# A change to a kernel

A Trainium2 kernel in Tile. Each change is traced through the code before it is run; then its result is given, and at the end why.

## The inputs

From the reference program:

~~~python
D_MODEL = 1024
BATCH = 1
SEQ = 512
DEPTH = 1
N_HEADS = 4
HEAD_DIM = D_MODEL // 8
MIX_W = N_HEADS * HEAD_DIM
N_BRANCH = 3
CHUNK = 64
GLA_RANK = 16
GLA_TAU = 16
CONV_K = 4
D_FF = 4 * D_MODEL
EPS = 1e-6
kernel_name = 'hybrid_mlstm_gla_gdn_block'
_first_inputs = setup_inputs
_narrow_inputs = setup_inputs
~~~

The reference program's inputs, by name, type and shape:

~~~text
x: float32 [1, 512, 1024]
w_in: float32 [1, 1024, 9248]
b_if: float32 [1, 8]
w_gla_lr: float32 [1, 16, 512]
b_gla: float32 [1, 512]
conv_gdn: float32 [1, 4, 1536]
a_log: float32 [1, 4]
dt_bias: float32 [1, 4]
g_norm_mix: float32 [1, 1024]
g_norm_mlp: float32 [1, 1024]
g_head_mlstm: float32 [1, 512]
g_head_gla: float32 [1, 512]
g_head_gdn: float32 [1, 512]
w_up: float32 [1, 3, 512, 1024]
w_out: float32 [1, 1024, 1024]
w_mlp_in: float32 [1, 1024, 4096]
w_mlp_out: float32 [1, 4096, 1024]
g_final: float32 [1024]
~~~

## The kernel

This version passes the check below.

~~~python
from contextlib import ExitStack
import concourse.bass as bass
import concourse.tile as tile
from concourse import mybir
from concourse._compat import with_exitstack
F32 = mybir.dt.float32
F32R = mybir.dt.float32r
I32 = mybir.dt.int32
U8 = mybir.dt.uint8
AF = mybir.ActivationFunctionType
ALU = mybir.AluOpType
P = 128
D = 1024
S = 512
H = 4
NC = 4
MW = 512
DFF = 4096
EPS = 1e-6
NEG = -1.0e30
NSLOT = 47
SLOTN = 516
NTMP = 5
NWARM = 10
C_ID, C_M0, C_M1, C_SGN, C_LV, C_N = 0, 128, 256, 384, 385, 449
P_GMIX, P_GMLP, P_GM, P_GL, P_GD, P_BGLA, P_CONV, P_BIAS, P_ALOG, P_N = 0, 8, 16, 20, 24, 28, 32, 80, 81, 82
T_DK, T_DV, T_DQ, T_MQ, T_MK, T_LQ, T_LK, T_GATE = 0, 2, 4, 6, 8, 10, 12, 14
G_DZ, G_MV, G_MO, G_LV, G_LR = 0, 1, 2, 3, 4
class Stream:
    def __init__(self):
        self.t = 0.0
        self.done = {}
        self.sides = []
    def cost(self, us):
        self.t += us
    def mark(self, key, lat=2.0):
        self.done[key] = self.t + lat
    def add(self, gen):
        self.sides.append([gen, 0.0, None])
    def poll(self):
        again = True
        while again:
            again = False
            for sd in list(self.sides):
                gen, ready, need = sd
                if need is not None:
                    if not all(k in self.done for k in need):
                        continue
                    ready = sd[1] = max(ready, max(self.done[k] for k in need))
                    sd[2] = None
                if ready > self.t:
                    continue
                try:
                    y = next(gen)
                except StopIteration:
                    self.sides.remove(sd)
                    continue
                if isinstance(y, tuple):
                    sd[2] = y
                else:
                    sd[1] = self.t + y
                again = True
                break
    def drain(self, key):
        while key not in self.done:
            self.t += 0.5
            self.poll()
            assert self.sides or key in self.done, key
        self.t = max(self.t, self.done[key])
@with_exitstack
def hybrid_block(ctx, tc, xT, w_cm, w_tm, w_sc, w_up, w_out, w_mi, w_mo, w_lr, prm, cst, g_fin, out, dbg=None):
    nc = tc.nc
    cp = ctx.enter_context(tc.tile_pool(name="cp", bufs=1))
    wp = ctx.enter_context(tc.tile_pool(name="wp", bufs=3))
    sp = ctx.enter_context(tc.tile_pool(name="sp", bufs=NSLOT))
    ep = ctx.enter_context(tc.tile_pool(name="ep", bufs=1))
    tp = ctx.enter_context(tc.tile_pool(name="tp", bufs=2))
    gp = ctx.enter_context(tc.tile_pool(name="gp", bufs=4, space=bass.MemoryType.PSUM))
    mp = ctx.enter_context(tc.tile_pool(name="mp", bufs=4, space=bass.MemoryType.PSUM))
    st = Stream()
    ctx.enter_context(tc.manual_schedule(engines={mybir.EngineType.PE}))
    def slot(name, dt=F32, n=S):
        return sp.tile([P, SLOTN], dt, name=name, tag="s")[:, :n]
    def tmp(name, dt=F32):
        return ep.tile([P, S], dt, name=name, tag="e", bufs=NTMP)
    def gps(name):
        return gp.tile([P, 512], F32, name=name, tag="g")
    def mps(name):
        return mp.tile([P, 512], F32, name=name, tag="m")
    def small(name, n, dt=F32, bufs=4):
        return tp.tile([P, n], dt, name=name, tag=f"t{n}", bufs=bufs)
    def h4(t):
        return t.rearrange("p (a b) -> p a b", a=4)
    def bc(col, n=P):
        return col.unsqueeze(2).broadcast_to([col.shape[0], col.shape[1], n])
    def blk(i, w=P):
        return slice(i * w, (i + 1) * w)
    def mm(o, a, b, start=True, stop=True):
        nc.tensor.matmul(o, a, b, start=start, stop=stop)
        st.cost(max(0.056, o.shape[-1] / 600.0))
    def tr(o, a, idn=None):
        nc.tensor.transpose(o, a, ident if idn is None else idn)
        st.cost(max(0.056, o.shape[-1] / 1200.0))
    def mm3(ps, ah, al, bh, bl, first, last):
        nc.tensor.matmul(ps, al, bh, start=first, stop=False)
        nc.tensor.matmul(ps, ah, bl, start=False, stop=False)
        nc.tensor.matmul(ps, ah, bh, start=False, stop=last)
        st.cost(3 * max(0.109, ps.shape[-1] / 2360.0))
    def rsqrt(o, v, n):
        i = small("rs_i", n, I32)
        t = small("rs_t", n)
        y = i.bitcast(F32)
        nc.vector.tensor_single_scalar(i, v.bitcast(I32), 1, op=ALU.logical_shift_right)
        nc.vector.tensor_scalar(i, i, -1.0, float(0x5F3759DF), op0=ALU.mult, op1=ALU.add)
        for k in range(3):
            nc.vector.tensor_mul(t, y, y)
            nc.vector.scalar_tensor_tensor(t, t, -0.5, v, op0=ALU.mult, op1=ALU.mult)
            nc.vector.scalar_tensor_tensor(o if k == 2 else y, t, 1.5, y, op0=ALU.add, op1=ALU.mult)
    def behind(*engines):
        es = ExitStack()
        for g in engines:
            last = next((i for i in reversed(nc.cur_bb.bb.instructions) if i.engine == g.engine), None)
            if last is not None:
                es.enter_context(tc.issue_after(last))
        return es
    cs = cp.tile([P, C_N], F32, name="cs")
    pr = cp.tile([P, P_N], F32, name="pr")
    nc.gpsimd.dma_start(pr, prm)
    nc.gpsimd.dma_start(cs[:, :C_LV], cst[:, :C_LV])
    ident = cs[:, C_ID:C_ID + P]
    ones = cp.tile([P, 1], F32, name="ones")
    nc.vector.memset(ones, 1.0)
    xh = cp.tile([P, 8, S], F32R, name="uh", tag="uh")
    xl = cp.tile([P, 8, S], F32R, name="ul", tag="ul")
    xk, vh, vl = [], [], []
    onem = slot("onem", n=P)
    nc.vector.memset(onem, 1.0)
    def token_sums(pss, sums):
        for t in range(4):
            mm(pss[:, t:t + 1], sums[:, blk(t)], ones)
    pss = mps("pss")
    rc = cp.tile([P, 4], F32, name="rc")
    for i in range(NWARM):
        mm(pss[:, P:2 * P], onem, onem)
    def gen_u():
        acc = slot("xacc")
        for k in range(8):
            yield (f"x{k}",)
            sq = tmp(f"xsq{k}") if k else acc
            nc.scalar.activation(sq, xk[k], AF.Square)
            if k:
                nc.gpsimd.tensor_add(acc, acc, sq)
        yield 4.45
        token_sums(pss, acc)
        v = small("v4", 4)
        nc.vector.tensor_scalar(v, pss[:, :4], 1.0 / D, EPS, op0=ALU.mult, op1=ALU.add)
        rsqrt(rc, v, 4)
        for t in range(4):
            nc.gpsimd.tensor_mul(mv[t][:, :, :P], mv[t][:, :, :P], bc(rc[:, t:t + 1].broadcast_to([P, 4])))
        dg = tmp("dg")
        for t in range(4):
            nc.vector.tensor_scalar_mul(dg[:, blk(t)], ident, rc[:, t:t + 1])
        yield 4.79
        prb = mps("prb")
        for t in range(4):
            mm(prb[:, blk(t)], onem, dg[:, blk(t)])
        rb = slot("rb")
        nc.scalar.copy(rb, prb)
        for k in range(8):
            uf = tmp(f"uf{k}")
            nc.vector.scalar_tensor_tensor(uf, xk[k], pr[:, P_GMIX + k:P_GMIX + k + 1], rb, op0=ALU.mult, op1=ALU.mult)
            nc.scalar.copy(xh[:, k], uf)
            nc.vector.tensor_sub(xl[:, k], uf, xh[:, k].bitcast(F32))
        st.mark("u")
    def load_w(src, name):
        a, b = src.shape[1], src.shape[2]
        r = wp.tile([P, a, b], F32, name=name + "r", tag="raw")
        nc.sync.dma_start(r, src)
        h_ = wp.tile([P, a, b], F32R, name=name + "h", tag="wh")
        l_ = wp.tile([P, a, b], F32R, name=name + "l", tag="wl")
        nc.scalar.copy(h_, r)
        nc.vector.tensor_sub(l_, r, h_.bitcast(F32))
        return h_, l_
    def load_w1(src, name):
        r = slot(name + "r")
        nc.sync.dma_start(r, src)
        h_, l_ = slot(name + "h", F32R), slot(name + "l", F32R)
        nc.scalar.copy(h_, r)
        nc.vector.tensor_sub(l_, r, h_.bitcast(F32))
        return h_, l_
    def proj_cm(idx, name, evac):
        for j in range(2):
            wh, wl = load_w(w_cm[2 * idx + j], f"{name}{j}")
            ps = gps(f"{name}p{j}")
            for k in range(8):
                mm3(ps, wh[:, k], wl[:, k], xh[:, k], xl[:, k], k == 0, k == 7)
                st.poll()
            evac(j, ps)
        st.mark(name)
    def proj_tm(g, name, evac, fromv=False):
        pss = [gps(f"{name}p{t}") for t in range(4)]
        for half in range(2):
            for q in range(2):
                wh, wl = load_w(w_tm[g, 2 * half + q], f"{name}{half}{q}")
                for t in range(4):
                    for kk in range(2):
                        k = half * 4 + q * 2 + kk
                        ah, al = (vh[k], vl[k]) if fromv else (xh[:, k], xl[:, k])
                        mm3(pss[t], ah[:, blk(t)], al[:, blk(t)], wh[:, kk], wl[:, kk], k == 0, k == 7)
                    if half and q:
                        evac(t, pss[t])
                    st.poll()
        st.mark(name)
    def silu2_to(dst, ps, name):
        sg = tmp(name)
        nc.scalar.activation(sg, ps, AF.Tanh, scale=0.5)
        nc.vector.scalar_tensor_tensor(dst, sg, 1.0, ps, op0=ALU.add, op1=ALU.mult)
    def softplus_(yt, nm):
        e = tmp(nm + "e")
        nc.scalar.activation(e, yt, AF.Abs)
        nc.scalar.activation(e, e, AF.Exp, scale=-1.0)
        ln = tmp(nm + "ln")
        nc.scalar.activation(ln, e, AF.Ln, bias=1.0)
        w = tmp(nm + "w")
        nc.vector.tensor_scalar(w, e, 1.0, -1.0, op0=ALU.add, op1=ALU.add)
        nc.gpsimd.tensor_sub(e, e, w)
        nc.gpsimd.tensor_add(ln, ln, e)
        nc.vector.scalar_tensor_tensor(yt, yt, 0.0, ln, op0=ALU.max, op1=ALU.add)
    def branch_out(tok, gcol, nm, res):
        for h in range(4):
            ps = mps(f"{nm}o{h}")
            for c in range(4):
                tr(ps[:, blk(c)], tok[c][:, blk(h)])
            g = pr[:, gcol + h:gcol + h + 1]
            hh = slot(f"{nm}hh{h}", F32R)
            hl = slot(f"{nm}hl{h}", F32R)
            nc.scalar.mul(hh, ps, g)
            nc.vector.scalar_tensor_tensor(hl, ps, g, hh.bitcast(F32), op0=ALU.mult, op1=ALU.subtract)
            res.append((hh, hl))
            yield 0.0
        st.mark(nm, 12.29)
    mv, smo = [None] * 4, [None] * 4
    def mv_evac(t, ps):
        v = slot(f"mv{t}", n=516).rearrange("p (h d) -> p h d", h=4)
        nc.gpsimd.memset(v[:, :, P:P + 1], 1.0)
        nc.scalar.copy(v[:, :, :P], h4(ps))
        mv[t] = v
    def smo_evac(t, ps):
        smo[t] = slot(f"smo{t}")
        nc.scalar.activation(smo[t], ps, AF.Sigmoid, scale=rc[:, t:t + 1])
    st.add(gen_u())
    pmv = [gps(f"mvp{t}") for t in range(4)]
    for k in range(8):
        x_ = slot(f"xk{k}")
        nc.sync.dma_start(x_, xT[k])
        g = pr[:, P_GMIX + k:P_GMIX + k + 1]
        h_, l_ = slot(f"vh{k}", F32R), slot(f"vl{k}", F32R)
        nc.scalar.mul(h_, x_, g)
        nc.vector.scalar_tensor_tensor(l_, x_, g, h_.bitcast(F32), op0=ALU.mult, op1=ALU.subtract)
        xk.append(x_)
        vh.append(h_)
        vl.append(l_)
        wh, wl = load_w1(w_tm[G_MV, k // 2, :, k % 2], f"mv{k}")
        for t in range(4):
            mm3(pmv[t], h_[:, blk(t)], l_[:, blk(t)], wh, wl, k == 0, k == 7)
        st.mark(f"x{k}", 1.25)
        st.poll()
    for t in range(4):
        mv_evac(t, pmv[t])
    st.mark("mv")
    with behind(nc.sync):
        proj_tm(G_MO, "mo", smo_evac, fromv=True)
    st.drain("u")
    wsh, wsl = load_w(w_sc, "sc")
    psc = gps("psc")
    for k in range(8):
        mm3(psc, wsh[:, k], wsl[:, k], xh[:, k], xl[:, k], k == 0, k == 7)
        st.poll()
    nc.scalar.dma_start(cs[:, C_LV:], cst[:, C_LV:])
    st.mark("sc")
    rows = slot("rows", F32R)
    col = cp.tile([P, 4, 4, 4], F32, name="col")
    b_c, B_c, a_c, lb_c = (col[:, :, g].rearrange("p c h -> p h c") for g in range(4))
    cw = cp.tile([P, 7, 16], F32, name="cw")
    def hc(i):
        return cw[:, i].rearrange("p (h c) -> p h c", h=4)
    NB, BETA, NBE, ENM, EKT, RK, RQ = range(7)
    bl = cp.tile([P, 16], F32, name="bl")
    ebl = cp.tile([P, 16], F32, name="ebl")
    eb = cp.tile([P, 16], F32, name="eb")
    scr = nc.dram_tensor("scr_rows", (12, S), F32, kind="Internal").ap()
    em = [[None, None] for _ in range(4)]
    def gen_scalars():
        yield ("sc",)
        nc.scalar.copy(rows[:96], psc[:96])
        nc.vector.tensor_sub(rows[32:64], psc[32:64], rows[32:64].bitcast(F32))
        y = tmp("scy")
        nc.vector.tensor_scalar(y, psc, pr[:, P_BIAS:P_BIAS + 1], cs[:, C_SGN:C_SGN + 1], op0=ALU.add, op1=ALU.mult)
        li = tmp("li")
        nc.vector.tensor_copy(li[64:68], y[64:68])
        softplus_(y, "sc")
        scl = small("scl", 1)
        nc.scalar.activation(scl, pr[:, P_ALOG:P_ALOG + 1], AF.Exp)
        nc.vector.tensor_scalar(y, y, scl, -1.0, op0=ALU.mult, op1=ALU.mult)
        csum = tmp("csum")
        nc.gpsimd.memset(csum, 0.0)
        one = ones.broadcast_to([P, S])
        nc.vector.tensor_tensor_scan(csum[32:36], one[32:36], y[32:36], 0.0, op0=ALU.mult, op1=ALU.add)
        for c in range(4):
            nc.vector.tensor_tensor_scan(csum[0:4, blk(c)], one[0:4, :P], y[0:4, blk(c)], 0.0, op0=ALU.mult, op1=ALU.add)
        nc.vector.tensor_sub(csum[64:68], li[64:68], csum[32:36])
        nc.vector.tensor_copy(csum[96:100], y[96:100])
        crow = tmp("crow")[0:4]
        nc.vector.tensor_add(crow, csum[0:4], csum[96:100])
        mrow = tmp("mrow")
        nc.vector.tensor_tensor_scan(mrow[64:68], csum[64:68], csum[64:68], 0.0, op0=ALU.max, op1=ALU.max)
        nmrow = tmp("nmrow")
        nc.vector.tensor_scalar_mul(nmrow[64:68], mrow[64:68], -1.0)
        nc.sync.dma_start(scr[0:4], csum[0:4])
        nc.sync.dma_start(scr[4:8], crow)
        nc.sync.dma_start(scr[8:12], nmrow[64:68])
        yield 19.2
        pcol = mps("pcol")
        for c in range(4):
            tr(pcol[:, blk(c)], csum[:, blk(c)])
        nc.vector.tensor_copy(col, pcol.rearrange("p (c g r) -> p c g r", c=4, g=4)[:, :, :, 0:4])
        pcm = mps("pcm")
        for c in range(4):
            tr(pcm[:, blk(c, 4)], mrow[64:68, blk(c)], cs[64:68, C_ID + 64:C_ID + 68])
        nc.vector.tensor_scalar_mul(hc(NB), b_c, -1.0)
        nc.scalar.activation(hc(BETA), lb_c, AF.Exp)
        nc.scalar.activation(eb.rearrange("p (h c) -> p h c", h=4), b_c, AF.Exp)
        t16 = small("t16", 16)
        t44 = t16.rearrange("p (h c) -> p h c", h=4)
        nc.vector.tensor_add(t44, lb_c, b_c)
        nc.scalar.activation(hc(NBE), t44, AF.Exp)
        nc.vector.tensor_scalar_mul(cw[:, NBE], cw[:, NBE], -1.0)
        t16 = small("t16", 16)
        t44 = t16.rearrange("p (h c) -> p h c", h=4)
        nc.vector.tensor_add(t44, B_c, pcm[:, :16].rearrange("p (c h) -> p h c", c=4))
        nc.scalar.activation(hc(ENM), t44, AF.Exp, scale=-1.0)
        msk = cs[:, C_M0:C_M0 + 256].rearrange("p (o a b) -> p o a b", o=1, a=2).broadcast_to([P, 2, 2, P])
        for h in range(4):
            for u in range(2):
                e = slot(f"em{h}{u}").rearrange("p (c a b) -> p c a b", c=2, a=2)
                for i in range(2):
                    nc.sync.dma_start(e[:, :, i, :], scr[4 * i + h, blk(u, 256)].rearrange("(c t) -> c t", c=2).partition_broadcast(P))
                nc.vector.tensor_copy(bl[:, 4 * h + 2 * u:4 * h + 2 * u + 2], e[:, :, 0, P - 1])
                nc.gpsimd.tensor_add(e, e, msk)
                em[h][u] = e
        nc.scalar.activation(ebl, bl, AF.Exp)
        t16 = small("t16", 16)
        nc.vector.tensor_add(t16, bl, cw[:, NB])
        nc.scalar.activation(cw[:, EKT], t16, AF.Exp)
        st.mark("cols", 8.28)
    st.add(gen_scalars())
    kc, vc, qc = [None] * 4, [None] * 4, [None] * 4
    def conv_evac(which, dst, h0):
        def f(j, ps):
            h = h0 + j
            w = lambda i: pr[:, P_CONV + (which * 4 + h) * 4 + i:P_CONV + (which * 4 + h) * 4 + i + 1]
            a = slot(f"cv{which}{h}")
            nc.scalar.mul(a, ps, w(3))
            for d in (1, 2, 3):
                nc.vector.scalar_tensor_tensor(a[:, d:], ps[:, :S - d], w(3 - d), a[:, d:], op0=ALU.mult, op1=ALU.add)
            sg = tmp("cvs")
            nc.scalar.activation(sg, a, AF.Sigmoid)
            nc.gpsimd.tensor_mul(a, a, sg)
            dst[h] = a
            st.mark(f"cv{which}{h}", 17.0)
        return f
    knh, knT, bvh = [None] * 4, [None] * 4, [None] * 4
    def gen_k(h):
        yield (f"cv1{h}", "cols")
        pk = mps(f"pk{h}")
        for c in range(4):
            tr(pk[:, blk(c)], kc[h][:, blk(c)])
        ssk = small("ssk", 4)
        for c in range(4):
            sq = small("sqk", P)
            nc.scalar.activation(sq, pk[:, blk(c)], AF.Square, accum_out=ssk[:, c:c + 1])
        v4 = small("v4", 4)
        nc.vector.tensor_scalar_add(v4, ssk, EPS)
        rsqrt(cw[:, RK, blk(h, 4)], v4, 4)
        k_ = slot(f"kn{h}")
        nc.vector.tensor_mul(h4(k_), h4(pk), bc(cw[:, RK, blk(h, 4)]))
        knh[h] = k_
        yield 10.0
        pk = mps(f"pkt{h}")
        for c in range(4):
            tr(pk[:, blk(c)], k_[:, blk(c)])
        t = slot(f"knT{h}")
        nc.scalar.copy(t, pk)
        knT[h] = t
        st.mark(f"kn{h}", 3.6)
        nc.gpsimd.tensor_mul(h4(k_), h4(k_), bc(cw[:, EKT, blk(h, 4)]))
    def gen_v(h):
        yield (f"cv2{h}", "cols")
        pv = mps(f"pv{h}")
        for c in range(4):
            tr(pv[:, blk(c)], vc[h][:, blk(c)])
        t = slot(f"bv{h}")
        nc.vector.tensor_mul(h4(t), h4(pv), bc(cw[:, BETA, blk(h, 4)]))
        bvh[h] = t
    ub = slot("ub")
    ub4 = ub.rearrange("p (c h t) -> p c h t", c=4, h=4)
    def gen_q(h):
        yield (f"cv0{h}", f"kn{h}")
        for u in range(2):
            for c in range(2):
                nc.scalar.activation(em[h][u][:, c], em[h][u][:, c], AF.Exp, bias=cw[:, NB, h * 4 + 2 * u + c:h * 4 + 2 * u + c + 1])
        for u in range(2):
            pg = mps(f"pg{h}{u}")
            for cc in range(2):
                c = u * 2 + cc
                kk = knT[h][:, blk(c)]
                mm(pg[:, cc * 256:cc * 256 + P], kk, qc[h][:, blk(c)])
                mm(pg[:, cc * 256 + P:cc * 256 + 256], kk, kk)
            ev = em[h][u].rearrange("p c a b -> p (c a b)")
            nc.vector.tensor_mul(ev, ev, pg)
            for i in range(4):
                sl = blk(i, 32)
                (nc.vector if u else nc.gpsimd).tensor_scalar_mul(ub4[sl, 2 * u:2 * u + 2, h, :], em[h][u][sl, :, 1, sl], -1.0)
        st.mark(f"pg{h}", 0.49)
    def gen_rq():
        yield tuple(f"pg{h}" for h in range(4))
        yield 52.75
        ssq = tp.tile([P, 16], F32, name="ssq", bufs=1)
        for h in range(4):
            pq = mps(f"pqt{h}")
            for c in range(4):
                tr(pq[:, blk(c)], qc[h][:, blk(c)])
            for c in range(4):
                nc.scalar.activation(small("sqk", P), pq[:, blk(c)], AF.Square, accum_out=ssq[:, 4 * h + c:4 * h + c + 1])
            yield 13.12
        nc.vector.tensor_scalar(ssq, ssq, float(P), float(P) * EPS, op0=ALU.mult, op1=ALU.add)
        rsqrt(cw[:, RQ], ssq, 16)
        st.mark("rq")
    dz = [None] * 4
    hdT = []
    def gen_gdn():
        yield tuple(f"pg{h}" for h in range(4)) + ("cv22", "cv23")
        scu = nc.dram_tensor("scr_u", (4, 32, 16, 32), F32, kind="Internal").ap()
        scx = nc.dram_tensor("scr_x", (4, 16, 32, 32), F32, kind="Internal").ap()
        Z = tp.tile([64, 32, 32], F32, name="Z", bufs=1)
        nc.sync.dma_start(scu.rearrange("i s c t -> (i s) (c t)"), ub)
        for i in range(4):
            nc.sync.dma_start(Z[blk(i, 16)], scu[i].rearrange("s c t -> c s t"))
        Zf = Z.rearrange("p a b -> p (a b)")
        tm = tp.tile([64, 256], F32, name="tmU", bufs=1)
        with behind(nc.gpsimd):
            for s in range(30, 0, -1):
                n = 31 - s
                t_ = tm[:, :s * n].rearrange("p (a b) -> p a b", a=s)
                nc.gpsimd.tensor_mul(t_, Z[:, 0:s, s:s + 1].broadcast_to([64, s, n]), Z[:, s:s + 1, s + 1:].broadcast_to([64, s, n]))
                nc.gpsimd.tensor_add(Z[:, 0:s, s + 1:], Z[:, 0:s, s + 1:], t_)
            nc.gpsimd.memset(Zf[:, ::33], 1.0)
        nc.sync.dma_start(scx.rearrange("i c s t -> (i c) (s t)"), Zf)
        xb = slot("xb")
        for i in range(4):
            nc.sync.dma_start(xb[blk(i, 32)].rearrange("p (c t) -> p c t", c=16), scx[i].rearrange("c s t -> s c t"))
        xb4 = xb.rearrange("p (c h t) -> p c h t", c=4, h=4)
        yield 50.0
        xn = slot("xn")
        xn4 = xn.rearrange("p (c h t) -> p c h t", c=4, h=4)
        with behind(nc.vector, nc.gpsimd):
            nc.vector.transpose(xn, xb)
            for h in range(4):
                for i in range(4):
                    for u in range(2):
                        (nc.vector if u else nc.gpsimd).tensor_copy(em[h][u][blk(i, 32), :, 1, blk(i, 32)], xb4[blk(i, 32), 2 * u:2 * u + 2, h, :])
        yield 13.8
        pY = mps("pY")
        for c in range(4):
            for h in range(4):
                o = blk(c * 4 + h, 32)
                for i in (0, 2):
                    mm(pY[blk(i + 1, 32), o], em[h][c // 2][blk(i, 32), c % 2, 1, blk(i + 1, 32)], xn4[blk(i, 32), c, h, :])
        Yt = slot("Yt")
        for i in (1, 3):
            nc.vector.tensor_scalar_mul(Yt[blk(i, 32)], pY[blk(i, 32)], -1.0)
        yield 6.88
        pZ = mps("pZ")
        pT = mps("pT")
        for c in range(4):
            for h in range(4):
                o = blk(c * 4 + h, 32)
                e = em[h][c // 2][:, c % 2, 1]
                for i in (0, 2):
                    mm(pZ[blk(i, 32), o], Yt[blk(i + 1, 32), o], e[blk(i + 1, 32), blk(i + 1, 32)])
                mm(pT[32:64, o], e[32:64, 32:64], Yt[32:64, o])
        Tn = [slot(f"Tn{u}").rearrange("p (a t) -> p a t", a=8) for u in range(2)]
        for u in range(2):
            us = blk(u, 256)
            nc.gpsimd.memset(Tn[u][0:32, :, 32:64], 0.0)
            nc.vector.tensor_copy(Tn[u][0:32, :, 0:32], xn[0:32, us].rearrange("p (a t) -> p a t", a=8))
            nc.vector.tensor_copy(Tn[u][32:64, :, 32:64], xn[32:64, us].rearrange("p (a t) -> p a t", a=8))
            nc.vector.tensor_copy(Tn[u][32:64, :, 0:32], pT[32:64, us].rearrange("p (a t) -> p a t", a=8))
        for i in (0, 2):
            z4 = pZ[blk(i, 32)].rearrange("p (c h t) -> p c h t", c=4, h=4)
            for h in range(4):
                for u in range(2):
                    nc.scalar.copy(em[h][u][blk(i, 32), :, 1, blk(i + 1, 32)], z4[:, 2 * u:2 * u + 2, h])
        yield 1.79
        for half in range(2):
            pY = mps("pY2")
            for c in range(2):
                for h in range(4):
                    mm(pY[64:128, blk(c * 4 + h, 64)], em[h][half][0:64, c, 1, 64:128], Tn[half][0:64, c * 4 + h, :])
            nc.vector.tensor_scalar_mul(Tn[half][64:128], pY[64:128].rearrange("p (a t) -> p a t", a=8), -1.0)
        yield 4.35
        for half in range(2):
            pZ = mps("pZ2")
            for c in range(2):
                for h in range(4):
                    mm(pZ[0:64, blk(c * 4 + h, 64)], Tn[half][64:128, c * 4 + h, :], em[h][half][64:128, c, 1, 64:128])
            z4 = pZ[0:64].rearrange("p (c h t) -> p c h t", c=2, h=4)
            for h in range(4):
                nc.scalar.copy(em[h][half][0:64, :, 1, 64:128], z4[:, :, h])
        yield 19.76
        yield ("dz", "rq")
        Sst = None
        hd = []
        for c in range(4):
            if c:
                pk = mps(f"pks{c}")
                for h in range(4):
                    mm(pk[:, blk(h)], knT[h][:, blk(c)], Sst[:, blk(h)])
                r_ = slot(f"r{c}")
                for h in range(4):
                    nc.vector.scalar_tensor_tensor(r_[:, blk(h)], pk[:, blk(h)], cw[:, NBE, h * 4 + c:h * 4 + c + 1], bvh[h][:, blk(c)],
                                                   op0=ALU.mult, op1=ALU.add)
                pq = mps(f"pqs{c}")
                for h in range(4):
                    mm(pq[:, blk(h)], qc[h][:, blk(c)], Sst[:, blk(h)])
                oq = tmp(f"oq{c}")
                for h in range(4):
                    nc.scalar.mul(oq[:, blk(h)], pq[:, blk(h)], eb[:, h * 4 + c:h * 4 + c + 1])
                yield 4.93
            pn = mps(f"pvn{c}")
            for h in range(4):
                mm(pn[:, blk(h)], em[h][c // 2][:, c % 2, 1], r_[:, blk(h)] if c else bvh[h][:, blk(0)])
            vn = slot(f"vn{c}")
            nc.scalar.copy(vn, pn)
            yield 2.45
            if c < 3:
                pu = mps(f"pu{c}")
                for h in range(4):
                    mm(pu[:, blk(h)], knh[h][:, blk(c)], vn[:, blk(h)])
                Sn = slot(f"S{c}")
                if c:
                    for h in range(4):
                        nc.vector.scalar_tensor_tensor(Sn[:, blk(h)], Sst[:, blk(h)], ebl[:, h * 4 + c:h * 4 + c + 1], pu[:, blk(h)],
                                                       op0=ALU.mult, op1=ALU.add)
                else:
                    nc.scalar.copy(Sn, pu)
                Sst = Sn
            po = mps(f"po{c}")
            for h in range(4):
                mm(po[:, blk(h)], em[h][c // 2][:, c % 2, 0], vn[:, blk(h)])
            o_ = tmp(f"o{c}")
            if c:
                nc.vector.tensor_add(o_, oq, po)
            else:
                nc.scalar.copy(o_, po)
            ss = small("sso", 4)
            for h in range(4):
                sq = small("sqk", P)
                nc.scalar.activation(sq, o_[:, blk(h)], AF.Square, scale=cw[:, RQ, h * 4 + c:h * 4 + c + 1], accum_out=ss[:, h:h + 1])
            v4 = small("v4", 4)
            nc.vector.tensor_scalar(v4, ss, 4.0 / P, 4.0 * EPS, op0=ALU.mult, op1=ALU.add)
            f4 = small("f4", 4)
            rsqrt(f4, v4, 4)
            nc.vector.tensor_mul(f4, f4, hc(RQ)[:, :, c])
            for h in range(4):
                nc.vector.scalar_tensor_tensor(dz[c][:, blk(h)], o_[:, blk(h)], f4[:, h:h + 1], dz[c][:, blk(h)], op0=ALU.mult, op1=ALU.mult)
            hd.append(dz[c])
            if dbg is not None:
                nc.sync.dma_start(dbg["hd"][blk(c)], hd[c])
            yield 7.39
        yield 12.94
        yield from branch_out(hd, P_GD, "hd", hdT)
    for h in range(4):
        st.add(gen_k(h))
        st.add(gen_v(h))
        st.add(gen_q(h))
    st.add(gen_rq())
    st.add(gen_gdn())
    for i in range(2):
        proj_cm(T_DK + i, f"dk{i}", conv_evac(1, kc, 2 * i))
        proj_cm(T_DQ + i, f"dq{i}", conv_evac(0, qc, 2 * i))
        proj_cm(T_DV + i, f"dv{i}", conv_evac(2, vc, 2 * i))
    mq, mk = [None] * 4, [None] * 4
    def keep(dst, h0, nm, scale=None):
        def f(j, ps):
            t = slot(f"{nm}{h0 + j}")
            if scale is None:
                nc.scalar.copy(t, ps)
            else:
                nc.scalar.mul(t, ps, scale)
            dst[h0 + j] = t
        return f
    hmT = []
    mss = cp.tile([P, 16], F32, name="mss")
    def gen_mlstm(h):
        yield ("mv", "mo", f"mk{h // 2}", "cols") + ((f"mqk{h - 1}",) if h else ())
        nm = ep.tile([P, S], F32, name=f"nm{h}", tag="nm", bufs=3)
        nc.sync.dma_start(nm, scr[8 + h].partition_broadcast(P))
        md = ep.tile([P, S], F32, name=f"md{h}", tag="nm", bufs=3)
        nc.vector.tensor_add(h4(md), h4(nm), cs[:, C_M0:C_M0 + P].rearrange("p (o b) -> p o b", o=1).broadcast_to([P, 4, P]))
        yield 5.0
        pt = []
        for j in range(4):
            e = ep.tile([P, S], F32, name=f"me{h}{j}", tag="me", bufs=5)
            bias = a_c[:, h, j:j + 1]
            with behind(nc.scalar):
                nc.scalar.activation(e[:, blk(j)], md[:, blk(j)], AF.Exp, bias=bias)
            if j < 3:
                nc.scalar.activation(e[:, (j + 1) * P:], nm[:, (j + 1) * P:], AF.Exp, bias=bias)
            pq = mps(f"mqk{h}{j}")
            mm(pq[:, j * P:], mk[h][:, blk(j)], mq[h][:, j * P:])
            nc.vector.tensor_mul(e[:, j * P:], e[:, j * P:], pq[:, j * P:])
            pt.append(e)
            yield 0.75
        st.mark(f"mqk{h}", 0.0)
        yield 1.23
        for t2 in range(2):
            pn = mps(f"mn{h}{t2}")
            n2 = pn[:, :2 * (P + 1)].rearrange("p (t d) -> p t d", t=2)
            for tt in range(2):
                t = 2 * t2 + tt
                for j in range(t + 1):
                    mm(n2[:, tt], pt[j][:, blk(t)], mv[j][:, h, :], start=(j == 0), stop=(j == t))
            den = n2[:, :, P]
            d2 = small("d2", 2)
            nc.vector.tensor_scalar_mul(d2, den, -1.0)
            nc.vector.tensor_max(d2, d2, den)
            nc.vector.tensor_max(d2, d2, cw[:, ENM, h * 4 + 2 * t2:h * 4 + 2 * t2 + 2])
            r2 = small("r2", 2)
            nc.vector.reciprocal(r2, d2)
            for tt in range(2):
                t = 2 * t2 + tt
                nc.vector.scalar_tensor_tensor(smo[t][:, blk(h)], n2[:, tt, :P], r2[:, tt:tt + 1], smo[t][:, blk(h)], op0=ALU.mult, op1=ALU.mult)
                nc.scalar.activation(small("sqk", P), smo[t][:, blk(h)], AF.Square, accum_out=mss[:, 4 * t + h:4 * t + h + 1])
            yield 0.0
        st.mark(f"mn{h}", 5.03)
    def gen_mfin():
        yield tuple(f"mn{h}" for h in range(4))
        hm = smo
        nc.vector.tensor_scalar(mss, mss, 1.0 / P, EPS, op0=ALU.mult, op1=ALU.add)
        f16 = small("f16", 16)
        rsqrt(f16, mss, 16)
        for t in range(4):
            (nc.vector if t % 2 else nc.gpsimd).tensor_mul(h4(hm[t]), h4(hm[t]), bc(f16[:, blk(t, 4)]))
            if dbg is not None:
                nc.sync.dma_start(dbg["hm"][blk(t)], hm[t])
        yield 3.5
        yield from branch_out(hm, P_GM, "hm", hmT)
    for h in range(4):
        st.add(gen_mlstm(h))
    st.add(gen_mfin())
    def dz_evac(t, ps):
        dz[t] = slot(f"dz{t}")
        silu2_to(dz[t], ps, "dzs")
    for i in range(2):
        proj_cm(T_MQ + i, f"mq{i}", keep(mq, 2 * i, "mqs", float(P) ** -0.5))
        proj_cm(T_MK + i, f"mk{i}", keep(mk, 2 * i, "mks"))
    proj_tm(G_DZ, "dz", dz_evac)
    lq, lk, lv, lr = [None] * 4, [None] * 4, [None] * 4, [None] * 4
    lsum = cp.tile([P, 16], F32, name="lsum")
    elt = cp.tile([P, 16], F32, name="elt")
    lAT, lqe, lkt = [None] * 4, [None] * 4, [None] * 4
    hlT = []
    lrw = slot("lrw", F32R)
    def lmask(i):
        m = cs[:, C_LV + i * 16:C_LV + (i + 1) * 16].bitcast(U8)
        L = 8 >> i
        return m.rearrange("p (o n l) -> p o n l", o=1, l=L).broadcast_to([P, 4, 64 // L, L])
    def gen_gla(h):
        yield ("lv", f"lk{h // 2}") + ((f"la{h - 1}",) if h else ()) + ((f"lA{h - 3}",) if h > 2 else ())
        if h == 0:
            lrr = tmp("lrr")
            nc.sync.dma_start(lrr[:96], w_lr)
            nc.scalar.copy(lrw[:96], lrr[:96])
            nc.vector.tensor_sub(lrw[64:96], lrr[64:96], lrw[64:96].bitcast(F32))
            yield 3.75
        pz = mps(f"pz{h}")
        mm(pz, lrw[:96, blk(h)], rows[:96])
        yb = tmp(f"lb{h}")
        nc.vector.tensor_scalar(yb, pz, pr[:, P_BGLA + h:P_BGLA + h + 1], -1.0, op0=ALU.add, op1=ALU.mult)
        softplus_(yb, "lg")
        nc.vector.tensor_scalar_mul(yb, yb, -1.0 / 16.0)
        b = ep.tile([P, S], F32, name=f"lbs{h}", tag="nm", bufs=3)
        for c in range(4):
            nc.vector.tensor_tensor_scan(b[:, blk(c)], ones.broadcast_to([P, P]), yb[:, blk(c)], 0.0, op0=ALU.mult, op1=ALU.add)
        nc.vector.tensor_copy(lsum[:, blk(h, 4)], h4(b)[:, :, P - 1])
        nc.scalar.activation(elt[:, blk(h, 4)], lsum[:, blk(h, 4)], AF.Exp)
        qe_ = slot(f"lqe{h}")
        nc.scalar.activation(qe_[:, P:], b[:, P:], AF.Exp)
        nc.gpsimd.tensor_mul(qe_[:, P:], qe_[:, P:], lq[h][:, P:])
        ke_ = tmp(f"lke{h}")
        for c in range(3):
            nc.scalar.activation(ke_[:, blk(c)], b[:, blk(c)], AF.Exp, scale=-1.0, bias=lsum[:, 4 * h + c:4 * h + c + 1])
        nc.vector.tensor_mul(ke_[:, :3 * P], ke_[:, :3 * P], lk[h][:, :3 * P])
        lqe[h] = qe_
        st.mark(f"la{h}", 9.0)
        yield 17.0
        At = slot(f"lAT{h}")
        A4 = h4(At)
        nc.gpsimd.memset(At, 0.0)
        lAT[h] = At
        pk = mps(f"lpk{h}")
        for c in range(3):
            tr(pk[:, blk(c)], ke_[:, blk(c)])
        lkt[h] = slot(f"lkt{h}")
        nc.scalar.copy(lkt[h][:, :3 * P], pk[:, :3 * P])
        for li_, L in enumerate((64, 32, 16, 8, 4, 2, 1)):
            nb = S // (2 * L)
            b3 = b.rearrange("p (n x) -> p n x", x=2 * L)
            w = ep.tile([P, S], F32, name=f"lw{h}", tag="me", bufs=5)
            w3 = w.rearrange("p (n x) -> p n x", x=2 * L)
            k3 = lk[h].rearrange("p (n x) -> p n x", x=2 * L)
            q3 = lq[h].rearrange("p (n x) -> p n x", x=2 * L)
            nc.gpsimd.tensor_sub(w3[:, :, :L + 1], b3[:, :, L:L + 1].broadcast_to([P, nb, L + 1]), b3[:, :, :L + 1])
            if L > 1:
                nc.gpsimd.tensor_sub(w3[:, :, L + 1:], b3[:, :, L + 1:], b3[:, :, L:L + 1].broadcast_to([P, nb, L - 1]))
            nc.scalar.activation(w, w, AF.Exp)
            q_ = q3[:, :, L:]
            if L > 1:
                wq = ep.tile([P, 256], F32, name=f"lwq{h}", tag="mq", bufs=4).rearrange("p (n l) -> p n l", l=L)
                nc.vector.tensor_mul(wq, w3[:, :, L:], q_)
                q_ = wq
            nc.vector.tensor_mul(w3[:, :, :L + 1], w3[:, :, :L + 1], k3[:, :, :L + 1])
            pl = mps(f"ll{h}{L}")
            p4 = pl[:, :256].rearrange("p (c n l) -> p c n l", c=4, l=L)
            nh = 64 // L
            if L >= 16:
                for c in range(4):
                    for i in range(nh):
                        o = c * P + i * 2 * L
                        mm(p4[i * 2 * L:i * 2 * L + L + 1, c, i], w[:, o:o + L + 1], q_[:, c * nh + i])
                if L == 64:
                    for c in range(4):
                        mm(pl[0:1, 256 + c:257 + c], lk[h][:, c * P:c * P + 1], lq[h][:, c * P:c * P + 1])
                    nc.vector.tensor_copy(A4[0:1, :, 0:1], pl[0:1, 256:260].unsqueeze(2))
                for i in range(nh):
                    r0 = i * 2 * L
                    nc.vector.tensor_copy(A4[r0:r0 + L + 1, :, r0 + L:r0 + 2 * L], p4[r0:r0 + L + 1, :, i])
            else:
                for c in range(4):
                    mm(p4[:, c], w[:, blk(c)], q_[:, c * nh:(c + 1) * nh])
                nc.vector.copy_predicated(At.rearrange("p (c n x) -> p c n x", c=4, x=2 * L)[:, :, :, L:], lmask(li_ - 3), p4)
            yield 3.2
        st.mark(f"lA{h}", 8.84)
    lss = cp.tile([P, 16], F32, name="lss")
    def gen_lfin():
        yield ("lr",) + tuple(f"lA{h}" for h in range(4))
        Sst = None
        for c in range(4):
            if c < 3:
                pu = mps(f"lu{c}")
                for h in range(4):
                    mm(pu[:, blk(h)], lkt[h][:, blk(c)], lv[c][:, blk(h)])
                Sn = slot(f"lS{c}")
                if c:
                    for h in range(4):
                        nc.vector.scalar_tensor_tensor(Sn[:, blk(h)], Sst[:, blk(h)], elt[:, h * 4 + c:h * 4 + c + 1], pu[:, blk(h)],
                                                       op0=ALU.mult, op1=ALU.add)
                else:
                    nc.scalar.copy(Sn, pu)
            po = mps(f"lo{c}")
            for h in range(4):
                mm(po[:, blk(h)], lAT[h][:, blk(c)], lv[c][:, blk(h)], start=True, stop=(c == 0))
                if c:
                    mm(po[:, blk(h)], lqe[h][:, blk(c)], Sst[:, blk(h)], start=False, stop=True)
            Sst = Sn
            for h in range(4):
                nc.scalar.activation(small("sqk", P), po[:, blk(h)], AF.Square, accum_out=lss[:, 4 * c + h:4 * c + h + 1])
            nc.vector.tensor_mul(lr[c], lr[c], po)
            yield 0.0
        nc.vector.tensor_scalar(lss, lss, 4.0 / P, 4.0 * EPS, op0=ALU.mult, op1=ALU.add)
        f16 = small("f16", 16)
        rsqrt(f16, lss, 16)
        for c in range(4):
            (nc.vector if c % 2 else nc.gpsimd).tensor_mul(h4(lr[c]), h4(lr[c]), bc(f16[:, blk(c, 4)]))
            if dbg is not None:
                nc.sync.dma_start(dbg["hl"][blk(c)], lr[c])
        yield 6.15
        yield from branch_out(lr, P_GL, "hl", hlT)
    yt, yh, yl = [None] * 8, [None] * 8, [None] * 8
    def merge(bi, n, hT, key):
        for dp in range(4):
            sgs = [None, None]
            def gate_evac(j, ps):
                sgs[j] = slot(f"sg{n}{dp}{j}")
                nc.scalar.activation(sgs[j], ps, AF.Tanh, scale=0.5)
            proj_cm(T_GATE + n * 4 + dp, f"gt{n}{dp}", gate_evac)
            if dp == 0:
                st.drain(key)
            uh, ul = load_w(w_up[n, dp], f"ups{n}{dp}")
            for j in range(2):
                d = dp * 2 + j
                ps = gps(f"upp{n}{d}")
                for k in range(4):
                    mm3(ps, uh[:, k, blk(j)], ul[:, k, blk(j)], hT[k][0], hT[k][1], k == 0, k == 3)
                    st.poll()
                sg = sgs[j]
                nc.vector.scalar_tensor_tensor(sg, sg, 1.0, ps, op0=ALU.add, op1=ALU.mult)
                if bi == 0:
                    yt[d] = sg
                elif bi == 1:
                    nc.gpsimd.tensor_add(yt[d], yt[d], sg)
                else:
                    nc.vector.tensor_add(yt[d], yt[d], sg)
                    yh[d] = slot(f"yh{d}", F32R)
                    yl[d] = slot(f"yl{d}", F32R)
                    nc.scalar.mul(yh[d], yt[d], 0.5)
                    nc.vector.scalar_tensor_tensor(yl[d], yt[d], 0.5, yh[d].bitcast(F32), op0=ALU.mult, op1=ALU.subtract)
    merge(0, 0, hmT, "hm")
    def lv_evac(t, ps):
        lv[t] = slot(f"lv{t}")
        nc.scalar.copy(lv[t], ps)
    def lr_evac(t, ps):
        lr[t] = slot(f"lr{t}")
        silu2_to(lr[t], ps, "lrs")
    for h in range(4):
        st.add(gen_gla(h))
    st.add(gen_lfin())
    proj_tm(G_LV, "lv", lv_evac)
    for i in range(2):
        proj_cm(T_LQ + i, f"lq{i}", keep(lq, 2 * i, "lqs", float(P) ** -0.5))
        proj_cm(T_LK + i, f"lk{i}", keep(lk, 2 * i, "lks"))
    merge(1, 2, hdT, "hd")
    proj_tm(G_LR, "lr", lr_evac)
    merge(2, 1, hlT, "hl")
    x2T = [None] * 8
    uh2 = cp.tile([P, 8, S], F32R, name="uh2", tag="uh")
    ul2 = cp.tile([P, 8, S], F32R, name="ul2", tag="ul")
    x2 = [[None, None] for _ in range(4)]
    pss2 = mps("pss2")
    r2c = cp.tile([P, 4], F32, name="r2c")
    def gen_x2():
        acc = slot("x2acc")
        for d in range(8):
            yield (f"x2T{d}",)
            sq = tmp(f"x2sq{d}") if d else acc
            nc.scalar.activation(sq, x2T[d], AF.Square)
            if d:
                nc.gpsimd.tensor_add(acc, acc, sq)
            if d == 7:
                yield 32.75
                token_sums(pss2, acc)
            if d % 4 == 3:
                hf = d // 4
                for t in range(4):
                    ps = mps(f"x2p{t}{hf}")
                    for j in range(4):
                        tr(ps[:, blk(j)], x2T[4 * hf + j][:, blk(t)])
                    x2[t][hf] = slot(f"x2{t}{hf}")
                    nc.scalar.copy(x2[t][hf], ps)
                    yield 10.29
        v = small("v4", 4)
        nc.vector.tensor_scalar(v, pss2[:, :4], 1.0 / D, EPS, op0=ALU.mult, op1=ALU.add)
        nc.vector.reciprocal(r2c, v)
        st.mark("r2c")
    st.add(gen_x2())
    for d in range(8):
        wh, wl = load_w(w_out[d], f"wo{d}")
        xr = tmp(f"xr{d}")
        nc.sync.dma_start(xr, xT[d])
        ps = gps(f"wop{d}")
        for k in range(8):
            mm3(ps, wh[:, k], wl[:, k], yh[k], yl[k], k == 0, k == 7)
            st.poll()
        x2T[d] = slot(f"x2T{d}")
        nc.vector.tensor_add(x2T[d], xr, ps)
        g = pr[:, P_GMLP + d:P_GMLP + d + 1]
        nc.scalar.mul(uh2[:, d], x2T[d], g)
        nc.vector.scalar_tensor_tensor(ul2[:, d], x2T[d], g, uh2[:, d].bitcast(F32), op0=ALU.mult, op1=ALU.subtract)
        st.mark(f"x2T{d}", 1.14)
    NG = 8
    gf = [None, None]
    def mlp_in(g):
        hs_ = []
        for i in range(4):
            wh, wl = load_w(w_mi[g * 4 + i], f"mi{g}{i}")
            ps = gps(f"mip{g}{i}")
            for k in range(8):
                mm3(ps, wh[:, k], wl[:, k], uh2[:, k], ul2[:, k], k == 0, k == 7)
                st.poll()
            rl = tmp("rl")
            nc.scalar.activation(rl, ps, AF.Relu)
            a_h = slot("ah", F32R)
            a_l = slot("al", F32R)
            nc.scalar.activation(a_h, rl, AF.Square)
            nc.vector.tensor_mul(rl, rl, rl)
            nc.vector.tensor_sub(a_l, rl, a_h.bitcast(F32))
            hs_.append((a_h, a_l))
        return hs_
    def mlp_out(g, hs_):
        last = g == NG - 1
        wts = []
        for hf in range(2):
            w_ = []
            for i in range(2):
                if last and hf:
                    w_ += [load_w1(w_mo[g, hf, i, :, kk], f"mo{g}{hf}{i}{kk}") for kk in range(2)]
                else:
                    wh, wl = load_w(w_mo[g, hf, i], f"mo{g}{hf}{i}")
                    w_ += [(wh[:, kk], wl[:, kk]) for kk in range(2)]
            wts.append(w_)
        if last:
            for hf, t, c0, n in [(hf, t, 0, 512) for hf in range(2) for t in range(3)] + [(0, 3, 0, 512), (1, 3, 0, 256), (1, 3, 256, 256)]:
                cl = slice(c0, c0 + n)
                ps = gps(f"mop{g}{t}{hf}{c0}")[:, :n]
                for k in range(4):
                    mm3(ps, hs_[k][0][:, blk(t)], hs_[k][1][:, blk(t)], wts[hf][k][0][:, cl], wts[hf][k][1][:, cl], k == 0, k == 3)
                o = x2[t][hf][:, cl]
                nc.vector.scalar_tensor_tensor(o, ps, r2c[:, t:t + 1], o, op0=ALU.mult, op1=ALU.add)
                square_of(t, o)
                if hf and c0 + n == 512:
                    finish(t)
            return
        for hf in range(2):
            for t in range(4):
                ps = gps(f"mop{g}{t}{hf}")
                for k in range(4):
                    mm3(ps, hs_[k][0][:, blk(t)], hs_[k][1][:, blk(t)], wts[hf][k][0], wts[hf][k][1], k == 0, k == 3)
                nc.vector.scalar_tensor_tensor(x2[t][hf], ps, r2c[:, t:t + 1], x2[t][hf], op0=ALU.mult, op1=ALU.add)
    fss = cp.tile([P, 12], F32, name="fss")
    nsq = [0] * 4
    def square_of(t, o):
        sq = tmp("fsq")[:, :o.shape[-1]]
        nc.scalar.activation(sq, o, AF.Square, accum_out=fss[:, 3 * t + nsq[t]:3 * t + nsq[t] + 1])
        nsq[t] += 1
        if nsq[t] == 1:
            nc.gpsimd.tensor_mul(o, o, gf[0])
    def finish(t):
        nc.gpsimd.tensor_mul(x2[t][1], x2[t][1], gf[1])
        f = fss[:, 3 * t:3 * t + 3]
        v, s, y, h = (small(f"f{n}", 1) for n in "vsyh")
        nc.vector.tensor_scalar(v, f[:, 0:1], f[:, 1:2], D * EPS, op0=ALU.add, op1=ALU.add)
        if nsq[t] == 3:
            nc.vector.tensor_add(v, v, f[:, 2:3])
        nc.scalar.activation(s, v, AF.Sqrt)
        nc.vector.reciprocal(y, s)
        nc.vector.tensor_scalar(h, y, y, v, op0=ALU.mult, op1=ALU.mult)
        nc.vector.tensor_scalar(h, h, -0.5, 1.5, op0=ALU.mult, op1=ALU.add)
        for hf in range(2):
            nc.vector.tensor_scalar(x2[t][hf], x2[t][hf], y, h, op0=ALU.mult, op1=ALU.mult)
            (nc.scalar if hf else nc.sync).dma_start(out[blk(t), blk(hf, 512)], x2[t][hf])
    prev = mlp_in(0)
    for g in range(1, NG):
        cur = mlp_in(g)
        if g == 1:
            st.drain("r2c")
        if g == NG - 1:
            gf = [slot(f"gf{hf}") for hf in range(2)]
            for hf in range(2):
                nc.sync.dma_start(gf[hf], g_fin[blk(hf, 512)].partition_broadcast(P))
                nc.gpsimd.tensor_scalar_mul(gf[hf], gf[hf], float(D) ** 0.5)
        mlp_out(g - 1, prev)
        prev = cur
    mlp_out(NG - 1, prev)
_INS = ['xT', 'w_cm', 'w_tm', 'w_sc', 'w_up', 'w_out', 'w_mi', 'w_mo', 'w_lr', 'prm', 'cst', 'g_fin']
def _consts():
    import numpy as np
    c = np.zeros((P, C_N), np.float32)
    i = np.arange(P)
    c[:, C_ID:C_ID + P] = np.eye(P)
    s, t = i[:, None], i[None, :]
    c[:, C_M0:C_M0 + P] = np.where(t >= s, 0.0, NEG)
    c[:, C_M1:C_M1 + P] = np.where(t > s, 0.0, NEG)
    lv = np.zeros((P, 4, 64), np.uint8)
    for n, L in enumerate((8, 4, 2, 1)):
        m = np.arange(64)[None, :]
        t2 = m // L * 2 * L + L + m % L
        lv[:, n] = (s // (2 * L) == t2 // (2 * L)) & ((s % (2 * L) < L) | ((s == t2) & (m % L == 0)))
    c[:, C_LV:C_LV + 64] = lv.reshape(P, 256).view(np.float32)
    c[:, C_SGN] = 1.0
    c[32:36, C_SGN] = -1.0
    c[96:100, C_SGN] = -1.0
    return c
def _layout(inp):
    import numpy as np
    f = lambda n: np.asarray(inp[n])
    w = f('w_in')[0]
    o = dict(mq=0, mk=512, mv=1024, mo=1536, mi=2048, mf=2052, lq=2056, lk=2568, lv=3080, lr=3592, llr=4104,
             dq=4120, dk=4632, dv=5144, dz=5656, db=6168, da=6172, gates=6176)
    cm = lambda c0, n: w[:, c0:c0 + n].reshape(8, P, n // P, P).transpose(2, 1, 0, 3)
    w_cm = np.concatenate([cm(o[k], MW) for k in ('dk', 'dv', 'dq', 'mq', 'mk', 'lq', 'lk')] + [cm(o['gates'], 3 * D)])
    w_tm = np.stack([w[:, o[k]:o[k] + MW].reshape(4, 2, P, MW).transpose(0, 2, 1, 3) for k in ('dz', 'mv', 'mo', 'lv', 'lr')])
    sc = np.concatenate([w[:, o['da']:o['da'] + 4], w[:, o['llr']:o['llr'] + 16], w[:, o['mf']:o['mf'] + 4],
                         w[:, o['mi']:o['mi'] + 4], w[:, o['db']:o['db'] + 4]], axis=1)
    w_sc = np.zeros((P, 8, P), np.float32)
    for d0, s0, n in ((0, 0, 20), (32, 20, 4), (36, 4, 16), (64, 24, 4), (68, 4, 16), (96, 28, 4)):
        w_sc[:, :, d0:d0 + n] = sc.reshape(8, P, 32).transpose(1, 0, 2)[:, :, s0:s0 + n]
    w_up = f('w_up')[0].reshape(3, 4, P, 4, 256).transpose(0, 3, 2, 1, 4)
    w_out = f('w_out')[0].reshape(8, P, 8, P).transpose(2, 1, 0, 3)
    w_mi = f('w_mlp_in')[0].reshape(8, P, 32, P).transpose(2, 1, 0, 3)
    w_mo = f('w_mlp_out')[0].reshape(8, 2, 2, P, 2, 512).transpose(0, 4, 1, 3, 2, 5)
    w_lr = np.zeros((96, MW), np.float32)
    for r in (4, 36, 68):
        w_lr[r:r + 16] = f('w_gla_lr')[0]
    p = np.zeros((P, P_N), np.float32)
    p[:, P_GMIX:P_GMIX + 8] = f('g_norm_mix')[0].reshape(8, P).T
    p[:, P_GMLP:P_GMLP + 8] = f('g_norm_mlp')[0].reshape(8, P).T
    p[:, P_GM:P_GM + 4] = f('g_head_mlstm')[0].reshape(4, P).T
    p[:, P_GL:P_GL + 4] = f('g_head_gla')[0].reshape(4, P).T
    p[:, P_GD:P_GD + 4] = f('g_head_gdn')[0].reshape(4, P).T
    p[:, P_BGLA:P_BGLA + 4] = f('b_gla')[0].reshape(4, P).T
    p[:, P_CONV:P_CONV + 48] = f('conv_gdn')[0].reshape(4, 12, P).transpose(2, 1, 0).reshape(P, 48)
    p[0:4, P_BIAS] = f('dt_bias')[0]
    p[32:36, P_BIAS] = f('b_if')[0, 4:]
    p[64:68, P_BIAS] = f('b_if')[0, :4]
    p[0:4, P_ALOG] = f('a_log')[0]
    d = dict(xT=f('x')[0].T.reshape(8, P, S), w_cm=w_cm, w_tm=w_tm, w_sc=w_sc, w_up=w_up, w_out=w_out, w_mi=w_mi, w_mo=w_mo,
             w_lr=w_lr, prm=p, cst=_consts(), g_fin=f('g_final'))
    return {k: np.ascontiguousarray(v) for k, v in d.items()}
def kernel(**inputs):
    import concourse.bacc as bacc
    from concourse.bass_utils import run_bass_kernel_spmd
    nc = bacc.Bacc("TRN2", target_bir_lowering=False, num_devices=1)
    lay = _layout(inputs)
    arrays, args = {}, []
    for name in _INS:
        a = lay[name]
        arrays[f"in_{name}_dram"] = a
        args.append(nc.dram_tensor(f"in_{name}_dram", a.shape, mybir.dt.from_np(a.dtype), kind="ExternalInput").ap())
    o = nc.dram_tensor("out_0_dram", (S, D), F32, kind="ExternalOutput").ap()
    with tile.TileContext(nc) as tc:
        hybrid_block(tc, *args, o)
    r = run_bass_kernel_spmd(nc, [arrays], core_ids=[0])
    return r.results[0]["out_0_dram"].reshape(1, S, D)
~~~

## The check

Each version is built for the chip and then run in the instruction-level simulator with its race detector on. The run must end, and the outputs must be finite and agree with the reference within bounds. A version can fail by a data race, a semaphore race, a deadlock, NaN or inf, wrong values, a read of memory that it has not written, or a refusal by the build. The simulator fills memory that was never written with NaN and refuses most reads of bytes that still belong to an earlier tile. Tile gives a tile its slot at its first write; tiles of one tag take their slots in the order in which the code first writes them, while other ready work may be reordered; a deadlock over slots is found when the kernel is built.

## Change 1, to the kernel above

~~~diff
--- before.py
+++ after.py
@@ -18,8 +18,7 @@
 DFF = 4096
 EPS = 1e-6
 NEG = -1.0e30
-NSLOT = 47
-SLOTN = 516
+NSLOT = 45
 NTMP = 5
 NWARM = 10
 C_ID, C_M0, C_M1, C_SGN, C_LV, C_N = 0, 128, 256, 384, 385, 449
@@ -80,7 +79,7 @@
     st = Stream()
     ctx.enter_context(tc.manual_schedule(engines={mybir.EngineType.PE}))
     def slot(name, dt=F32, n=S):
-        return sp.tile([P, SLOTN], dt, name=name, tag="s")[:, :n]
+        return sp.tile([P, S], dt, name=name, tag="s")[:, :n]
     def tmp(name, dt=F32):
         return ep.tile([P, S], dt, name=name, tag="e", bufs=NTMP)
     def gps(name):
@@ -241,7 +240,7 @@
         st.mark(nm, 12.29)
     mv, smo = [None] * 4, [None] * 4
     def mv_evac(t, ps):
-        v = slot(f"mv{t}", n=516).rearrange("p (h d) -> p h d", h=4)
+        v = cp.tile([P, 516], F32, name=f"mv{t}").rearrange("p (h d) -> p h d", h=4)
         nc.gpsimd.memset(v[:, :, P:P + 1], 1.0)
         nc.scalar.copy(v[:, :, :P], h4(ps))
         mv[t] = v
~~~

### Trace

1. The diff, hunk by hunk.
 - Constants: `NSLOT` goes from 47 to 45 and `SLOTN` is removed.
 - `slot`: each tile of tag "s" in `sp` shrinks from 516 to 512 fp32.
 - `mv_evac`: the four `mv` tiles leave tag "s" for `cp` (bufs=1), under names mv0 to mv3. No PSUM tile, matmul, `st.cost` or yield changes.

2. Is a removed name or a wide view left over? `SLOTN` was read only in `slot`, and `n=516` was asked for only in `mv_evac`. Every other caller uses S or P. `.rearrange` directly on a tile already occurs for `lwq`. Closed.

3. Do four `cp` tiles at bufs=1 share one buffer? The call passes `name=f"mv{t}"` and no tag. The helpers pass explicit tags precisely because their names vary. Four names give four tags, so no sharing. This rests on the explicit name taking precedence over the variable `v`.

4. Who writes `mv` before its reads? `memset` covers column 128 of each 129 group and `nc.scalar.copy(v[:, :, :P], h4(ps))` covers the other 128. That is 4*129 = 516 columns, all written. `gen_u` scales them in place later; Tile tracks this as before. Closed.

5. Space, per partition, with 32-byte rounding.
 - `cp`: cs 1824, pr 352, ones 32, uh and ul 32768, rc 32, col 256, cw 448, bl/ebl/eb 192, mss/lsum/elt/lss 256, r2c 32, fss 64: 36256. Four mv at 2080: 8320. Sum 44576.
 - `wp`: 3 tags * 3 * 4096 = 36864.
 - `ep`: 10240 + 6144 + 10240 + 4096 = 30720.
 - `tp`: 128 + 256 + 128 + 2048 + 128 + 64 + 4096 + 1024 = 7872.
 - `sp`: 45 * 2048 = 92160.
 Total 212192. The Trainium skill's SBUF page gives about 208 KiB usable, 212992. It fits by several hundred bytes.

6. Are 45 slots enough while `mv` lives? Before, 47 less 4 left 43 for the rest; now 45 are left. Before `mv` exists, the first phase holds onem, acc, 24 of xk/vh/vl and a few weights, under 35. Closed there. The risk lies after `mn3`, where 47 became 45.

7. End of mLSTM: rows 1, em 8, kn 4, knT 4, qc 4, bv 4, dz 4 = 29. With smo 4 and hmT 8 it is 41. If `Tn` is then written, xn and two Tn give 44; Yt's last matmul precedes them. Fits.

8. `merge(0)` against the GDN scan: 29 + hmT 8 = 37. By the stream costs (0.651 per `mm3`, about 10.4 per `proj_cm`), chunk 1 falls near dp=2, with yt 4 and two sg: 43. At `r1`, S0 and r1 give at most 45. At `vn1`, r1's last reader is the `pn` matmul that feeds the copy, so S0 and vn1 again give 45.

9. At `S1`: S0, vn1 and S1 make 46. Does that deadlock? The `po` matmuls of chunk 1 are the last readers of `em[h][0]`, and need only `vn`, not `S1`. PE order is `pu`, then `po`, and nothing between them on PE waits for `S1`. So `po` completes, four em tiles are released, and `S1` takes one. The suspicion of step 9 costs a wait, not a cycle.

10. Could a seventh sg come before `vn1`? The dp=3 gate evacuation follows the dp=2 up-projections, roughly 10 µs after `vn1` by these costs. The margin is estimated, not exact. Later chunks hold 33 + yt 8 + 3 = 44.

11. GLA: yt 8, hdT 8, lv 4, sg 2 = 22; head 3 waits for `lA0`, so lq/lk are 6 by then, and lqe/lkt/lAT 12: 40, with rows and lrw little more. `merge(2)`: yh/yl, yt, hlT, sg stay below 40. Output projection: 16 + 8 + 8 + 1 = 33. MLP: x2 8, a_h/a_l 16, gf 2 and the last weights stay below 40.

12. Weighing: no new order or operand rule is at stake. The rankable faults are a slot deadlock at chunk 1 and a space refusal at several hundred bytes of slack. The riskiest access is the first write of `S1`, closed by `mm(po[:, blk(h)], em[h][c // 2][:, c % 2, 0], vn[:, blk(h)])`, which frees slots without it. The forecast is a pass, with the deadlock as the main doubt.

Verdict before the run: it passes the check (chance of passing: 73 in 100).

### Result

The version passed the check.

## Why change 1 passed

A near version deadlocked:

~~~text
DeadlockException: Deadlock detected!
Tile vn1_2796 (needed by I-2797, InstTensorCopy from kernel.py::543) is waiting for a slot of tag 's' of pool 'sp' (bufs=43); all of that tag's slots are held by S0_2644, bv0_1058, bv1_1140, bv2_1463, bv3_1503, cv00_715, cv01_754, cv02_1154, cv03_1224, dz0_2105, dz1_2134, dz2_2150, dz3_2166, em00_796, em01_801, em10_806, em11_811, em20_816, em21_821, em30_826, em31_831, hmhh0_2430, hmhh1_2439, hmhh2_2448, hmhh3_2457, hmhl0_2431, hmhl1_2440, hmhl2_2449, hmhl3_2458, kn0_923, kn1_954, kn2_1207, kn3_1280, knT0_1036, knT1_1044, knT2_1320, knT3_1389, rows_562, sg000_2390, sg001_2518, sg010_2599, sg0 [cut]
[cut]
~~~

From that version to this one:

~~~diff
--- before.py
+++ after.py
@@ -19,5 +19,5 @@
 EPS = 1e-6
 NEG = -1.0e30
-NSLOT = 43
+NSLOT = 45
 NTMP = 5
 NWARM = 10
~~~

The near run stops in chunk 1 of the GDN scan, during `merge(0, 0, hmT, "hm")`.

With `NSLOT = 43` the message stops at `vn1`. The holders that can be read, apart from the sg tiles, number 38: S0 1, bv 4, cv0 4, dz 4, em 8, hmhh and hmhl 8, kn 4, knT 4, rows 1. The other five are likely sg tiles, the last name or names being cut.

None can be freed. `pu` reads `vn1`, and PE has a manual schedule, so PE work placed after `pu` waits behind it. That includes the later merge matmuls that would release hmhh and hmhl. S0 waits for the `S1` update, which reads `pu`.

`NSLOT = 45` makes `vn1` the 44th tile and leaves one slot. If a sixth sg takes it before `S1`, `po` still runs: `mm(po[:, blk(h)], em[h][c // 2][:, c % 2, 0], vn[:, blk(h)])` is the last reader of the four `em[h][0]` tiles and needs no `S1`.

The 45 slots also fit. The four `mv` tiles in `cp` bring the total to 212192 bytes, against about 212992 usable by the SBUF page. The deciding rule, that a tile waits until a slot of its tag is released, comes from the message.

On a chip. No chip run of this version is shown, and a pass in the simulator leaves that open.

The trace in hindsight. The forecast was right. Steps 8 and 9 decided it, with the fit in step 5, whose sums recount correctly.

Step 8 is false at "S0 and vn1 again give 45": the near run had 43 holders, so `vn1` makes 44. Its "43" before `r1` is also too high: `r1` got a slot among 43 beside S0, so at most 41 tiles stood before those two. Step 9's "S0, vn1 and S1 make 46" carries the same count on: with `vn1` the 44th, `S1` is the 45th, and the 46th only if a sixth sg comes before it.

Step 12 is false at "The riskiest access is the first write of `S1`": the near run stops earlier, at `vn1`.

Step 3 rested on a guess about tile names, step 6's "under 35" on an estimate, and step 10 on estimated costs. The pass settles the slot-deadlock and space doubts for this build. No second fault was asserted.

To carry over. When a slot pool is shrunk, count the live tiles at each first write inside interleaved generators, and check whether any holder can be released without PE work queued behind a reader of the waiting tile. When tiles move to another pool, add up the space again.
